# Expert stage: hidden-activation staging ring, gate-matrix store granularity, and the order of loads and stores on the sync queue

A Trainium2 kernel in raw Bass, reviewed for correctness before it was run.

## The reference

~~~python
import math
import jax
import jax.numpy as jnp
from jax import lax
import numpy as np
D_MODEL = 1024
BATCH = 1
SEQ = 512
DEPTH = 2
N_A_LAYERS = DEPTH // 2
N_B_LAYERS = DEPTH - N_A_LAYERS
HEAD_DIM = 64
ROPE_DIMS = HEAD_DIM // 4
ROPE_THETA = 500000.0
NORM_EPS = 1e-5
Q_BLOCK = 128
DIFF_HEADS = 6
DIFF_V_DIM = 2 * HEAD_DIM
DIFF_QK_WIDTH = DIFF_HEADS * 2 * HEAD_DIM
DIFF_V_WIDTH = DIFF_HEADS * DIFF_V_DIM
MEM_TOKENS = 256
MEM_HEADS = 4
MEM_Q_WIDTH = MEM_HEADS * HEAD_DIM
DIL_GROUPS = ((128, 1), (512, 4), (2048, 16))
DIL_HEADS = 12
DIL_BLOCK = 128
DIL_QK_WIDTH = len(DIL_GROUPS) * DIL_HEADS * HEAD_DIM
A_IN_WIDTH = 2 * DIFF_QK_WIDTH + DIFF_V_WIDTH + MEM_Q_WIDTH
B_IN_WIDTH = DIL_QK_WIDTH + MEM_Q_WIDTH
MIX_OUT_WIDTH = DIFF_V_WIDTH + MEM_Q_WIDTH
PEER_HEADS = 8
PEER_N_KEYS = 128
PEER_N_EXPERTS = PEER_N_KEYS ** 2
PEER_TOPK = 16
PEER_QUERY_DIM = 256
PEER_HALF = PEER_QUERY_DIM // 2
PEER_CHUNK = 128
kernel_name = "hybrid_diffattn_dilated_peer_yoco"
def rmsnorm(x, g):
    xf = x.astype(jnp.float32)
    y = xf * lax.rsqrt(jnp.mean(xf * xf, axis=-1, keepdims=True) + NORM_EPS)
    return (y * g.astype(jnp.float32)).astype(x.dtype)
def rope_tables(seq):
    inv = ROPE_THETA ** (-jnp.arange(0, ROPE_DIMS, 2, dtype=jnp.float32) / ROPE_DIMS)
    ang = jnp.arange(seq, dtype=jnp.float32)[:, None] * inv[None, :]
    return jnp.cos(ang), jnp.sin(ang)
def partial_rope(t, cos, sin):
    half = ROPE_DIMS // 2
    rot = t[..., :ROPE_DIMS].astype(jnp.float32)
    x1, x2 = rot[..., :half], rot[..., half:]
    c = cos[None, :, None, :]
    s = sin[None, :, None, :]
    rotated = jnp.concatenate([x1 * c - x2 * s, x2 * c + x1 * s], axis=-1).astype(t.dtype)
    return jnp.concatenate([rotated, t[..., ROPE_DIMS:]], axis=-1)
def diff_attention(q, k, v, lam, subln_g, lambda_init):
    B, S = q.shape[0], q.shape[1]
    qh = q.reshape(B, S, DIFF_HEADS, 2, HEAD_DIM).transpose(0, 2, 3, 1, 4)
    kh = k.reshape(B, S, DIFF_HEADS, 2, HEAD_DIM).transpose(0, 2, 3, 1, 4)
    vh = v.transpose(0, 2, 1, 3)
    scale = HEAD_DIM ** -0.5
    kpos = jnp.arange(S)
    def block(i):
        qb = lax.dynamic_slice_in_dim(qh, i * Q_BLOCK, Q_BLOCK, axis=3)
        s = jnp.einsum('bhpqd,bhpkd->bhpqk', qb, kh).astype(jnp.float32) * scale
        qpos = i * Q_BLOCK + jnp.arange(Q_BLOCK)
        causal = kpos[None, :] <= qpos[:, None]
        p = jax.nn.softmax(jnp.where(causal, s, -jnp.inf), axis=-1)
        a = p[:, :, 0] - lam * p[:, :, 1]
        return jnp.einsum('bhqk,bhkd->bhqd', a.astype(v.dtype), vh)
    o = lax.map(block, jnp.arange(S // Q_BLOCK))
    o = o.transpose(1, 0, 3, 2, 4).reshape(B, S, DIFF_HEADS, DIFF_V_DIM)
    o = rmsnorm(o, subln_g) * (1.0 - lambda_init)
    return o.reshape(B, S, DIFF_V_WIDTH)
def memory_attention(q, mem_k, mem_v):
    B, S = q.shape[0], q.shape[1]
    s = jnp.einsum('bshd,bmhd->bhsm', q, mem_k).astype(jnp.float32) * HEAD_DIM ** -0.5
    p = jax.nn.softmax(s, axis=-1)
    o = jnp.einsum('bhsm,bmhd->bshd', p.astype(q.dtype), mem_v)
    return o.reshape(B, S, MEM_Q_WIDTH)
def dilated_branch(q, k, v, window, dilation):
    B, S, H, Dh = q.shape
    L = S // dilation
    n_steps = window // dilation
    nb = -(-L // DIL_BLOCK)
    Lp = nb * DIL_BLOCK
    def split(t):
        t = t.reshape(B, L, dilation, H, Dh).transpose(0, 2, 3, 1, 4)
        t = jnp.pad(t, ((0, 0), (0, 0), (0, 0), (0, Lp - L), (0, 0)))
        return t.reshape(B, dilation, H, nb, DIL_BLOCK, Dh)
    def with_prev(t):
        prev = jnp.pad(t[:, :, :, :-1], ((0, 0), (0, 0), (0, 0), (1, 0), (0, 0), (0, 0)))
        return jnp.concatenate([prev, t], axis=4)
    qb = split(q)
    kc = with_prev(split(k))
    vc = with_prev(split(v))
    s = jnp.einsum('bdhnqc,bdhnkc->bdhnqk', qb, kc).astype(jnp.float32) * HEAD_DIM ** -0.5
    qi = jnp.arange(DIL_BLOCK)[:, None]
    kj = jnp.arange(2 * DIL_BLOCK)[None, :]
    dist = qi + DIL_BLOCK - kj
    blk = jnp.arange(nb)[:, None, None]
    valid = (dist >= 0) & (dist <= n_steps) & ((blk > 0) | (kj >= DIL_BLOCK))
    s = jnp.where(valid, s, -jnp.inf)
    m = jnp.max(s, axis=-1, keepdims=True)
    e = jnp.exp(s - m)
    den = jnp.sum(e, axis=-1, keepdims=True)
    o = jnp.einsum('bdhnqk,bdhnkc->bdhnqc', (e / den).astype(v.dtype), vc)
    lse = (m + jnp.log(den))[..., 0]
    def merge(t):
        t = t.reshape((B, dilation, H, Lp) + t.shape[5:])[:, :, :, :L]
        t = jnp.moveaxis(t, 3, 1)
        return t.reshape((B, S, H) + t.shape[4:])
    return merge(o), merge(lse)
def dilated_mixture(q_all, k_all, v_all):
    B, S = q_all.shape[0], q_all.shape[1]
    outs, lses = [], []
    for g, (window, dilation) in enumerate(DIL_GROUPS):
        sl = slice(g * DIL_HEADS, (g + 1) * DIL_HEADS)
        o, lse = dilated_branch(q_all[:, :, sl], k_all[:, :, sl], v_all[:, :, sl], window, dilation)
        outs.append(o)
        lses.append(lse)
    alpha = jax.nn.softmax(jnp.stack(lses, axis=0), axis=0)
    o = jnp.sum(alpha[..., None] * jnp.stack(outs, axis=0).astype(jnp.float32), axis=0)
    return o.astype(q_all.dtype).reshape(B, S, DIL_HEADS * HEAD_DIM)
def peer(xn, w_q, sub_keys, u, v):
    B, S, D = xn.shape
    T = B * S
    xt = xn.reshape(T, D)
    q = (xt @ w_q).reshape(T, PEER_HEADS, 2, PEER_HALF)
    s = jnp.einsum('thpc,hpnc->thpn', q, sub_keys).astype(jnp.float32)
    s1, i1 = lax.top_k(s[:, :, 0], PEER_TOPK)
    s2, i2 = lax.top_k(s[:, :, 1], PEER_TOPK)
    cand = (s1[..., :, None] + s2[..., None, :]).reshape(T, PEER_HEADS, PEER_TOPK * PEER_TOPK)
    cidx = (i1[..., :, None] * PEER_N_KEYS + i2[..., None, :]).reshape(T, PEER_HEADS, PEER_TOPK * PEER_TOPK)
    top_s, top_j = lax.top_k(cand, PEER_TOPK)
    expert = jnp.take_along_axis(cidx, top_j, axis=-1)
    gate = jax.nn.softmax(top_s, axis=-1).astype(xn.dtype)
    n_chunks = T // PEER_CHUNK
    def chunk(args):
        xc, ec, gc = args
        h = jax.nn.gelu(jnp.einsum('cd,chkd->chk', xc, u[ec]), approximate=False)
        return jnp.einsum('chk,chkd->cd', gc * h, v[ec])
    out = lax.map(chunk, (xt.reshape(n_chunks, PEER_CHUNK, D),
                          expert.reshape(n_chunks, PEER_CHUNK, PEER_HEADS, PEER_TOPK),
                          gate.reshape(n_chunks, PEER_CHUNK, PEER_HEADS, PEER_TOPK)))
    return out.reshape(B, S, D)
def setup_inputs(seed: int = 0) -> dict:
    key = jax.random.key(seed)
    ks = jax.random.split(key, 18)
    f32 = jnp.float32
    def nrm(k, shape, scale):
        return jax.random.normal(k, shape, f32) * scale
    def gain(k, shape):
        return 1.0 + 0.02 * jax.random.normal(k, shape, f32)
    D = D_MODEL
    return {
        "x": nrm(ks[0], (BATCH, SEQ, D), 1.0),
        "mem": nrm(ks[1], (BATCH, MEM_TOKENS, D), 1.0),
        "norm_mix": gain(ks[2], (DEPTH, D)),
        "a_w_in": nrm(ks[3], (N_A_LAYERS, D, A_IN_WIDTH), D ** -0.5),
        "a_lambda": nrm(ks[4], (N_A_LAYERS, 4, HEAD_DIM), 0.1),
        "a_subln": gain(ks[5], (N_A_LAYERS, DIFF_V_DIM)),
        "b_w_in": nrm(ks[6], (N_B_LAYERS, D, B_IN_WIDTH), D ** -0.5),
        "norm_mem": gain(ks[7], (DEPTH, D)),
        "w_mem_kv": nrm(ks[8], (DEPTH, D, 2 * MEM_Q_WIDTH), D ** -0.5),
        "w_out": nrm(ks[9], (DEPTH, MIX_OUT_WIDTH, D), MIX_OUT_WIDTH ** -0.5),
        "norm_ffn": gain(ks[10], (DEPTH, D)),
        "peer_wq": nrm(ks[11], (DEPTH, D, PEER_HEADS * PEER_QUERY_DIM), D ** -0.5),
        "peer_keys": nrm(ks[12], (DEPTH, PEER_HEADS, 2, PEER_N_KEYS, PEER_HALF), PEER_HALF ** -0.5),
        "peer_u": nrm(ks[13], (DEPTH, PEER_N_EXPERTS, D), D ** -0.5),
        "peer_v": nrm(ks[14], (DEPTH, PEER_N_EXPERTS, D), PEER_TOPK ** -0.5),
        "shared_norm": gain(ks[15], (D,)),
        "shared_w_kv": nrm(ks[16], (D, 2 * DIL_QK_WIDTH), D ** -0.5),
        "final_norm": gain(ks[17], (D,)),
    }
def reference(x, mem, norm_mix, a_w_in, a_lambda, a_subln, b_w_in, norm_mem, w_mem_kv, w_out,
              norm_ffn, peer_wq, peer_keys, peer_u, peer_v, shared_norm, shared_w_kv, final_norm):
    B, S, D = x.shape
    M = mem.shape[1]
    n_dil = len(DIL_GROUPS) * DIL_HEADS
    cos, sin = rope_tables(S)
    shared_k = None
    shared_v = None
    for l in range(DEPTH):
        h = rmsnorm(x, norm_mix[l])
        mkv = (rmsnorm(mem, norm_mem[l]) @ w_mem_kv[l]).reshape(B, M, 2, MEM_HEADS, HEAD_DIM)
        if l < N_A_LAYERS:
            proj = h @ a_w_in[l]
            q, k, v, q_mem = jnp.split(
                proj, [DIFF_QK_WIDTH, 2 * DIFF_QK_WIDTH, 2 * DIFF_QK_WIDTH + DIFF_V_WIDTH], axis=-1)
            q = partial_rope(q.reshape(B, S, 2 * DIFF_HEADS, HEAD_DIM), cos, sin)
            k = partial_rope(k.reshape(B, S, 2 * DIFF_HEADS, HEAD_DIM), cos, sin)
            v = v.reshape(B, S, DIFF_HEADS, DIFF_V_DIM)
            lambda_init = 0.8 - 0.6 * math.exp(-0.3 * l)
            lp = a_lambda[l].astype(jnp.float32)
            lam = jnp.exp(jnp.sum(lp[0] * lp[1])) - jnp.exp(jnp.sum(lp[2] * lp[3])) + lambda_init
            mix = diff_attention(q, k, v, lam, a_subln[l], lambda_init)
        else:
            proj = h @ b_w_in[l - N_A_LAYERS]
            q_dil, q_mem = jnp.split(proj, [DIL_QK_WIDTH], axis=-1)
            q_dil = partial_rope(q_dil.reshape(B, S, n_dil, HEAD_DIM), cos, sin)
            mix = dilated_mixture(q_dil, shared_k, shared_v)
        mo = memory_attention(q_mem.reshape(B, S, MEM_HEADS, HEAD_DIM), mkv[:, :, 0], mkv[:, :, 1])
        x = x + jnp.concatenate([mix, mo], axis=-1) @ w_out[l]
        x = x + peer(rmsnorm(x, norm_ffn[l]), peer_wq[l], peer_keys[l], peer_u[l], peer_v[l])
        if l == N_A_LAYERS - 1:
            kv = (rmsnorm(x, shared_norm) @ shared_w_kv).reshape(B, S, 2, n_dil, HEAD_DIM)
            shared_k = partial_rope(kv[:, :, 0], cos, sin)
            shared_v = kv[:, :, 1]
    return rmsnorm(x, final_norm)
_drawn_inputs = setup_inputs
def setup_inputs(seed=0):
    import zlib
    import numpy as np
    out = dict(_drawn_inputs(seed))
    spreads = {}
    factors = {'a_lambda': 3.219,
     'norm_mem': 7.605,
     'shared_norm': 7.251,
     'final_norm': 8.28,
     'a_subln': 2.968,
     'norm_ffn': 2.975}
    for name, (base, spread) in spreads.items():
        noise = np.random.default_rng([zlib.crc32(name.encode()), seed]).standard_normal(out[name].shape)
        drawn = base * np.exp(spread * noise) if base else spread * noise
        out[name] = jnp.asarray(drawn.astype(out[name].dtype))
    for name, factor in factors.items():
        out[name] = (out[name] * factor).astype(out[name].dtype)
    return out
~~~

## The kernel before

This version passed the check below.

Parts that the change does not touch are left out, as marked.

~~~python
import itertools
import math
from contextlib import ExitStack
import numpy as np
import concourse.bass as bass
from concourse import mybir
F32 = mybir.dt.float32
F32R = mybir.dt.float32r
BF16 = mybir.dt.bfloat16
F16 = mybir.dt.float16
U32 = mybir.dt.uint32
ALU = mybir.AluOpType
ACT = mybir.ActivationFunctionType
AX = mybir.AxisListType
ds = bass.ds
P = 128
D = 1024
S = 512
M = 256
HD = 64
KC = D // P
TT = S // P
MT = M // P
EPS = 1e-5
ROPE_DIMS = HD // 4
THETA = 500000.0
DIFF_HEADS = 6
MEM_HEADS = 4
DIL_HEADS = 12
DIL = 4
WINDOW0 = 128
DIL2 = 16
LAMBDA_INIT = 0.8 - 0.6 * math.exp(0.0)
SCALE = HD ** -0.5
NEG = -1e30
PARTNER = [(i + ROPE_DIMS // 2) % ROPE_DIMS if i < ROPE_DIMS else i for i in range(32)]
HEADS = 8
TOPK = 16
NK = 128
LOWEST = -3.4e38
HC = 2
CH = 2 * HC
NCH = NK // CH
TB = 32
NTB = S // TB
NR = 4
NH = 3
READY = 2
AHEAD = 2
SVK = 2
SVW = 384
SVP = 5
SVN = KC // SVK
ROWS = [0, 1, 2, 6, 7, 3, 4, 5], [0, 1, 2, 3, 4, 6, 7, 5]
W_AHEAD = 2
O_AHEAD = 1, 2
TURNED = 3
# ... lines 58 to 85 left out
class Stage:
    def __init__(self, nc, name):
        self.nc, self.name, self.ctx, self.sems = nc, name, ExitStack(), []
    def sb(self, name, shape, dt=F32, side=None):
        return self.ctx.enter_context(self.nc.sbuf_tensor(f"{self.name}_{name}", shape, dt, side=side))
    def ps(self, name, shape, dt=F32):
        return self.ctx.enter_context(self.nc.psum_tensor(f"{self.name}_{name}", shape, dt))
    def sem(self, name):
        self.sems.append(self.nc.alloc_semaphore(f"{self.name}_{name}"))
# ... lines 95 to 210 left out
def dilated_stage(nc, name, ident, ident_b, masks, h, w_dram, gain, rope, v, mem, mem_dram, o, mix_dram, raw, next_w, merge):
    HALF = 2 * P
    LEAD = MT // 2
    PAIRS = DIL_HEADS // 2
    PAIR_TILES = LEAD + 6 * PAIRS
    TILES = PAIR_TILES + MT - LEAD
    KSTEPS = TILES * KC
    EARLY = 2
    UP = DIL
    DIL_END = EARLY + UP * PAIRS
    UNITS = DIL_END + EARLY
    LAST = EARLY + UP * (PAIRS - 1)
    DENSE = LAST + 2
    LATE = LAST + UP + 1
    W = HD + 2
# ... lines 226 to 244 left out
    with st.ctx:
# ... lines 246 to 287 left out
        def _(sp):
            def load(m):
                sp.dma_start(w[:, m % 2, :, :], w_dram[m]).then_inc(w_loaded[m % 2], 16)
            def store_near(i):
# ... lines 292 to 652 left out
def front_stage(nc, a, consts, x, gains, rstd, h, mem0, mem_dram, raw, next_w, split, warm):
    PIECE = KC * P
    PIECES = 8
    RP = NR
    RW = 6
    AHEAD_F = 3
    EARLY_F = 3
# ... lines 660 to 668 left out
    with Stage(nc, "front") as st:
# ... lines 670 to 701 left out
        with nc.Block() as block:
            @block.sync
            def _(sp):
                def load(q):
                    if q >= RP:
                        wait_w_lo(sp, q - RP)
# ... lines 708 to 721 left out
                for n in range(AHEAD):
                    wait_w_lo(sp, PIECES - RP + n)
                    sp.dma_start(raw[:, slot(n), :].rearrange("p (k f) -> p k f", k=KC), next_w[n])\
                        .then_inc(next_loaded[n], 16)
                sp.wait_ge(taken, 4)
                sp.dma_start(mem_dram, mem1[:, :, :, :]).then_inc(stored, 16)
                sp.wait_ge(stored, 16)
# ... lines 729 to 739 left out
            def _(pe):
# ... lines 741 to 761 left out
                def keys(layer, k):
                    pe.wait_ge(mem_lo_ready[layer], k + 1)
                    for m in range(MT):
                        n = 4 * layer + m
                        q = 4 * layer + m
                        if k == 0:
                            wait_w_lo(pe, q)
                            if layer:
                                pe.wait_ge(taken, n - 3)
                        for s, (u, b) in enumerate(((0, 0), (1, 0), (0, 1))):
                            mm = pe.matmul(bank[:, n % 4, 0:M], w[u][:, q % RW, k * P:(k + 1) * P],
# ... lines 773 to 776 left out
                def values(layer, t):
                    n = 4 * layer + 2 + t
                    if layer:
                        pe.wait_ge(taken, n - 3)
                    for k in range(KC):
                        q, at = 4 * layer + 2 + k // (KC // 2), k % (KC // 2) * M
# ... lines 783 to 870 left out
            def _(dve):
# ... lines 872 to 889 left out
                def take(n):
                    layer, kind, t = n // 4, n // 2 % 2, n % 2
                    to = mem0[kind][:, t, :] if layer else mem1[:, kind, t, :]
                    dve.wait_ge(summed, n + 1)
                    dve.tensor_copy(to, bank[:, n % 4, 0:M]).then_inc(taken, 1)
                dve.memset(warm[:, 1:2], 0.0).then_inc(zeroed, 1)
                dve.wait_ge(mem_loaded[0], 16)
# ... lines 897 to 961 left out
                dve.wait_ge(x_lo_ready, KC)
                dve.wait_ge(taken, 8)
def first_mix_stage(nc, name, ident, ident_b, causal, h, w_feat, w_tok, rope, mem, o, neg_lam, subln, raw, next_w, ss, split, warm):
    NA = DIFF_HEADS
    CW = NA * P // 2
    HALF = 2 * P
    LEAD = MT
    QMEM = 2 * NA
    ITEMS = [("mem", 0), ("mem", 1), ("q", 0), ("k", 0), ("v", 0, 0), ("q", 1), ("v", 0, 1), ("k", 1), ("v", 0, 2),
             ("v", 0, 3), ("q", 2), ("k", 2), ("q", 3), ("v", 1, 0), ("k", 3), ("v", 1, 1), ("q", 4), ("k", 4),
             ("v", 1, 2), ("v", 1, 3), ("q", 5), ("k", 5)]
    KSTEPS = len(ITEMS) * KC
    TILE_ITEMS = [i for i, item in enumerate(ITEMS) if item[0] != "v"]
    item_of = {item: i for i, item in enumerate(ITEMS)}
    PREP_AT = {1: [2], 2: [3, "v0"], 3: [4], 4: [5], 6: [6], 8: [7], 10: ["v1"], 11: [8], 12: [9], 13: [10], 15: [11],
               17: [12], 18: [13]}
    PREPS = [p for i in sorted(PREP_AT) for p in PREP_AT[i]]
# ... lines 979 to 981 left out
    UNITS = [("mem", u) for u in range(MEM_HEADS)] + [("diff", hd, t) for hd in range(NA) for t in range(TT)]
    NUNITS = len(UNITS)
    last_unit = {hd: max(n for n, u in enumerate(UNITS) if u[:2] == ("diff", hd)) for hd in range(NA)}
    QUOTA = [5, 5, 5, 6, 6, 7, 7, 7, 9, 7, 7, 8, 9, 6, 6, 6, 7, 5, 6, 6, 7, 6, 6, 5, 6]
    LAST = len(QUOTA) - 1
    EARLY_HEADS = NA - 3
    MEAN = last_unit[EARLY_HEADS - 1] + 4
    ENDING = NUNITS - 1
# ... lines 990 to 1004 left out
    with st.ctx:
# ... lines 1006 to 1045 left out
        def _(sp):
            def load(q):
                if q >= 2 * AHEAD:
                    sp.wait_ge(lo_ready, first_piece[q - 2] + 2)
# ... lines 1050 to 1239 left out
        def _(dve, follow):
# ... lines 1241 to 1283 left out
            def mean():
                at = slice(0, EARLY_HEADS)
                dve.wait_ge(squared, TT * EARLY_HEADS)
                dve.tensor_scalar(ss[:, at, :], ss[:, at, :], 1.0 / P, EPS, ALU.mult, ALU.add).then_inc(meaned, 1)
            def normalise():
                at = slice(0, EARLY_HEADS)
                dve.wait_ge(rooted, 1)
                step(dve.reciprocal(ss[:, at, :], ss[:, at, :]))
# ... lines 1292 to 1396 left out
def out_stage(nc, name, mixing, rows, ident, w_dram, q_dram, o, strided, o_gain, x_gain, x, rstd, h, ring, ss, merge, mix_dram, warm):
    HALF = D // 2
    BANKS = 4
    STRIDED_TO = DIL_HEADS * HD // P
    o_ahead = O_AHEAD[strided]
    HEADS_LEFT = range(DIFF_HEADS - 3, DIFF_HEADS)
    LEFT = slice(HEADS_LEFT[0], HEADS_LEFT[-1] + 1)
    PAIR = DIL_HEADS // 2 - 1
    W = HD + 2
# ... lines 1406 to 1409 left out
    with st.ctx:
# ... lines 1411 to 1438 left out
        def tokens(t):
            return slice(t * P, (t + 1) * P)
        def half(c):
            return slice(c * HALF, (c + 1) * HALF)
        def turn_o(pe, k):
            if k >= BANKS:
# ... lines 1445 to 1448 left out
            else:
                mixing.o_ready(pe, rows[k])
            at = slice(rows[k] * P, (rows[k] + 1) * P)
            for t in range(TT):
                mm = pe.transpose(o_place(k, t), o[:, t, at], ident[:, :])
# ... lines 1454 to 1676 left out
    block.sems, block.query_loaded = st.sems, [(loaded[r], 16 * loads(KC + r)) for r in range(NR)]
    block.turn_o, block.upper_w, block.upper_o, block.lower_w, block.lower_o = turn_o, upper_w, upper_o, lower_w, lower_o
    block.query_split, block.x_added, block.x_turned, block.BANKS = q_lo_ready, added, x_lo_ready, BANKS
    return block
NQ = 2 * HEADS
NU = NK
FRONT = NQ + NU
BLOCKS = FRONT + NK
RG = 6
TD = TT - 1
SD = TD * P
NTD = SD // TB
def peer_stage(nc, name, before, ident, iota16, iota2, h, ring, src, x, rstd, rows_of, drams, warm, final=None, after=None):
    BATCH = 8
    GROUP = 4
    HELD = 2
    PIECES = 2
    LIFT = 2.0 ** 15
    TILE_BATCHES = P // BATCH
    BATCHES = TD * TILE_BATCHES
    ROUTE_PIECES = 9
    FULL = 4
    CANDS = FULL * TOPK + (TOPK - FULL) * FULL
    HK = HEADS * TOPK
    HALF = D // 2
    PAIRS = HK
    PART = 32
    wq, keys, u_dram, v_dram = src
    u_rows, v_rows, gain_row = rows_of
    g_dram, h_dram, x_dram = drams
    x_hi, x_lo = h
    raw, hi, lo = ring
    LIST_END = NQ + 2
    route_step = [LIST_END, LIST_END + 8, LIST_END + 41, LIST_END + 74]
    def exp_clock(t):
        return route_step[t] + 6
    def turns_after(t):
# ... lines 1714 to 1721 left out
    place_at = {place_block(k): k for k in range(BATCHES)}
    store_at = {place_block(k) + 2: k // (TB // BATCH) for k in range(BATCHES)
                if k % (TB // BATCH) == TB // BATCH - 1}
    WEIGH0 = place_block(BATCHES - 1) + 4
    GROUP0 = BLOCKS - NH
    FETCH0 = LIST_END + 10
    LAG = 3
    def row_tenths(n):
# ... lines 1730 to 1733 left out
        if n < WEIGH0:
            return 14
        return 7 if n < FRONT + 4 * CH else 13
    row_sums = list(itertools.accumulate(row_tenths(n) for n in range(BLOCKS + LAG)))
    def taken_rows(n):
        return min(2 * PAIRS, row_sums[n] // 10)
    def fetched(n):
        return taken_rows(n + LAG)
    def rows_step(count):
        return next(n for n in range(BLOCKS) if taken_rows(n) >= count)
    SUM0 = rows_step(2 * PAIRS) + 2
    hidden_step = {rows_step(PART * (i + 1)): i for i in range(PAIRS // PART)}
    in_route = {s + i for s in route_step for i in range(ROUTE_PIECES)}
    def by_pool(m):
        return m >= READY and (m - 2 <= LIST_END + ROUTE_PIECES or m - 2 in in_route)
    pool_los = [0]
    for m in range(BLOCKS):
        pool_los.append(pool_los[-1] + by_pool(m))
    block = Program()
    st = Stage(nc, name)
    with st.ctx:
        xrow, gate0, hid0, act0, w0 = [st.sb(n, [P, w], side="right") for n, w in (
            ("xrow", D), ("gate0", PAIRS), ("hid0", PAIRS), ("act0", PAIRS), ("w0", PAIRS))]
        expert = st.sb("expert", [P, PAIRS], U32, side="right")
        grow = st.sb("grow", [P, RG, D], side="right")
        h_sb = st.sb("h_sb", [P, 2, SD])
        with Stage(nc, name + "r") as early:
            qT = early.sb("qT", [P, 2, S])
            keysT = early.sb("keysT", [P, NQ, NK])
            gbuf = [x[:, :, :].rearrange("p a b -> p (a b)").rearrange("p (j t) -> p j t", t=TB),
                    early.sb("gbuf", [P, NK, TB])[:, :, :]]
            rows = early.sb("rows", [P, 2, BATCH // 2, NK, 2], F16)
            same = early.sb("same", [P, BATCH // 2, NK, 2], F16)
            cols = early.sb("cols", [P, 2, PIECES, BATCH // 2, NK, 2], F16)
            places = early.sb("places", [P, 2, SD], F16)
            piece0 = early.sb("piece0", [P, SD])
            rounded = early.sb("rounded", [P, P], F16)
            low = early.sb("low", [P, SD], F16)
            best = early.sb("best", [P, TT, NQ, TOPK])
            best_at = early.sb("best_at", [P, TT, NQ, TOPK], U32)
            rest = early.sb("rest", [P, TT, NK])
            best_b = early.sb("best_b", [P, NQ, TOPK, 2], F16)
            place_b = early.sb("place_b", [P, 2, HK], F16)
            table = early.sb("table", [P, 2 * HEADS * CANDS])
# ... lines 1778 to 1788 left out
            gate = early.sb("gate", [P, HEADS, TOPK])
            gsum = early.sb("gsum", [P, HEADS])
            idle = early.sb("idle", [P, 1])
            gate_ps = early.ps("gate_ps", [P, 2, GROUP, NK])
            s_ps = early.ps("s_ps", [P, 2, TT, NK])
            h_ps = early.ps("h_ps", [P, 2, 512])
            t_ps = early.ps("t_ps", [P, 512])
        w_raw = st.sb("w_raw", [P, 2, CH, SD])
        g_sb = st.sb("g_sb", [P, 2, NTD, CH, TB])
        w_hi = st.sb("w_hi", [P, 2, CH, SD], F32R)
        w_lo = st.sb("w_lo", [P, 2, CH, SD], F32R)
        acc = st.sb("acc", [P, 2, D])
        junk = st.sb("junk", [P, D])
        ssq = st.sb("ssq", [P, TT, 2])
        diag = st.sb("diag", [P, TT, P])
        bank = st.ps("bank", [P, TD, 2, 512])
        turn_ps = st.ps("turn_ps", [P, 2, 512])
        loaded = [st.sem(f"loaded{r}") for r in range(NR)]
        h_stored = [st.sem(f"h_stored{r}") for r in range(2)]
        g_stored = [st.sem(f"g_stored{r}") for r in range(2)]
        h_loaded = [st.sem(f"h_loaded{r}") for r in range(2)]
        g_loaded = [st.sem(f"g_loaded{r}") for r in range(2)]
        gathered = [st.sem(f"gathered{r}") for r in range(RG)]
        y_stored = [st.sem(f"y_stored{t}") for t in range(TT)]
        (halves_done, x_squared, x_halved, x_meaned, x_rooted, x_inverted, diag_ready, x_turned, x_hi_ready, x_lo_ready,
         final_loaded, scaled, scaled_act, gained) = [st.sem(s) for s in (
             "halves_done", "x_squared", "x_halved", "x_meaned", "x_rooted", "x_inverted", "diag_ready", "x_turned",
             "x_hi_ready", "x_lo_ready", "final_loaded", "scaled", "scaled_act", "gained")]
        (hi_ready, lo_pool, lo_dve, summed, taken, keys_loaded, scored, listed, own, shift_done, exped, routed, turned,
         cut, done, equal, rows_ready, cols_ready, multiplied, g_moved, weighted, w_hi_ready, w_lo_ready, x_loaded,
         xrow_ready, indexed, used, hidden, weighed, added, gain_loaded, x_stored, first_cols) = [st.sem(s) for s in (
             "hi_ready", "lo_pool", "lo_dve", "summed", "taken", "keys_loaded", "scored", "listed", "own", "shift_done",
             "exped", "routed", "turned", "cut", "done", "equal", "rows_ready", "cols_ready", "multiplied", "g_moved",
             "weighted", "w_hi_ready", "w_lo_ready", "x_loaded", "xrow_ready", "indexed", "used", "hidden", "weighed",
             "added", "gain_loaded", "x_stored", "first_cols")]
        def block_source(n):
            if n < NQ:
# ... lines 1826 to 1828 left out
            j = n - FRONT
            return v_dram[chunk_source(j // CH), :, j % CH, :]
        def chunk_source(c):
            return (c + NCH - HELD) % NCH
        def half_of(t, c, s):
            return t[:, c % 2, HC * s:HC * (s + 1), :].rearrange("p b d -> p (b d)")
        def half(c):
            return slice(c * HALF, (c + 1) * HALF)
        def tokens(t):
            return slice(t * P, (t + 1) * P)
        def x_half_done(t, c):
            return 2 if t == 0 else 2 * t + c + 1
        def wait_lo(eng, n):
            if n < READY:
                eng.wait_ge(before.query_split, n + 1)
            elif by_pool(n):
                eng.wait_ge(lo_pool, pool_los[n + 1])
            else:
                eng.wait_ge(lo_dve, n + 1 - READY - pool_los[n + 1])
        @block.keep("sync")
        def _(sp):
            def load(n):
                wait_lo(sp, n - NR)
                sp.dma_start(raw[:, n % NR, :], block_source(n)).then_inc(loaded[n % NR], 16)
            def store_h(n):
                j = n - NQ
                sp.wait_ge(taken, n + 1)
                sp.dma_start(h_dram[j // CH, :, j % CH, :], h_sb[:, j % 2, :]).then_inc(h_stored[j % 2], 16)
            def store_g(b, part):
                sp.wait_ge(g_moved, (b + 1) * (TB // GROUP))
                at = slice(part * NK // 2, (part + 1) * NK // 2)
                sp.dma_start(g_dram[:, b, at, :], gbuf[b % 2][:, at, :]).then_inc(g_stored[b % 2], 16)
            def load_hidden(c):
                sp.wait_ge(w_lo_ready, 2 * (c - 1))
                at = chunk_source(c)
                for r in range(2):
                    sp.wait_ge(h_stored[r], 16 * (at + 1) * CH // 2)
                sp.dma_start(w_raw[:, c % 2, :, :], h_dram[at]).then_inc(h_loaded[c % 2], 16)
            def load_gates(c):
                if c < 2:
                    for r in range(2):
                        sp.wait_ge(g_stored[r], 32 * (NTD // 2))
                else:
                    sp.wait_ge(w_lo_ready, 2 * (c - 1))
                at = chunk_source(c) * CH
                sp.dma_start(g_sb[:, c % 2, :, :, :], g_dram[:, 0:NTD, at:at + CH, :])\
                    .then_inc(g_loaded[c % 2], 16)
            sp.wait_ge(before.x_added, 2 * TT)
            sp.dma_start(grow[:, 0, :], gain_row).then_inc(gain_loaded, 16)
            sp.dma_start(keysT[:, :, :], keys).then_inc(keys_loaded, 16)
            sp.dma_start(x_dram, x[:, :, :]).then_inc(x_stored, 16)
            for n in range(BLOCKS + 1):
                if NQ < n <= FRONT - HELD * CH:
                    store_h(n - 1)
                if n + NR < BLOCKS:
                    load(n + NR)
                if n in store_at:
                    store_g(store_at[n], 0)
                if n - 1 in store_at:
                    store_g(store_at[n - 1], 1)
                for c in range(2):
                    if n == WEIGH0 + 2 * c + 1:
                        load_gates(c)
                if n >= FRONT and (n - FRONT) % CH == 0 and (n - FRONT) // CH + 2 < NCH:
                    load_hidden((n - FRONT) // CH + 2)
                    load_gates((n - FRONT) // CH + 2)
                if n == SUM0 + 1 and after is not None:
                    sp.wait_ge(used, 2 * PAIRS)
                    after().load_first(sp)
                if n == FRONT + 8:
                    sp.dma_start(x[:, :, :], x_dram).then_inc(x_loaded, 16)
                if n == FRONT + 40 and final is not None:
                    sp.wait_ge(used, PAIRS)
                    sp.dma_start(xrow[:, :], final[0]).then_inc(final_loaded, 16)
            if final is not None:
                for t in range(TT):
                    sp.wait_ge(scaled, t + 1)
                    if t:
# ... lines 1907 to 1911 left out
        def _(pool):
# ... lines 1913 to 1916 left out
            def fetch(g):
# ... lines 1918 to 1924 left out
                pool.indirect_dma_start(out=grow[:, g % RG, :], out_offset=None, in_=table,
                                        in_offset=bass.IndirectOffsetOnAxis(ap=expert[:, at:at + 1], axis=0))\
                    .then_inc(gathered[g % RG], 16)
            for n in range(BLOCKS):
                if n + 2 < BLOCKS and by_pool(n + 2):
                    lower(n + 2)
                for g in range(fetched(n - 1), fetched(n)):
                    fetch(g)
        @block.keep("tensor")
        def _(pe):
            def product(n, half):
                if half == 0:
                    wait_lo(pe, n)
                    if n >= 2:
                        pe.wait_ge(taken, n - 1)
                first = 0 if n < NQ else P
                if n == 0:
                    first = S // 2
                for k in range(KC // 2 * half, KC // 2 * (half + 1)):
                    if n == 0 and k % 2 == 0:
                        pe.wait_ge(before.x_turned, (TT - 1) * before.BANKS + k // 2 + 1)
                    at = slice(k * P, (k + 1) * P)
                    for s, (a, b) in enumerate(((hi, x_hi), (lo, x_hi), (hi, x_lo))):
                        mm = pe.matmul(h_ps[:, n % 2, first:S], a[:, n % NH, at], b[:, k, first:S],
                                       start=(k == 0 and s == 0), stop=(k == KC - 1 and s == 2))
                if half:
                    mm.then_inc(summed, 1)
            def first_query():
# ... lines 1953 to 1955 left out
                for k in range(KC):
                    at = slice(k * P, (k + 1) * P)
                    for s, (a, b) in enumerate(((hi, x_hi), (lo, x_hi), (hi, x_lo))):
                        pe.matmul(h_ps[:, 0, 0:S // 2], a[:, 0, at], b[:, k, 0:S // 2],
                                  start=(k == 0 and s == 0), stop=(k == KC - 1 and s == 2))
            def scores(hp):
                pe.wait_ge(taken, hp + 1)
                if hp == 0:
                    pe.wait_ge(keys_loaded, 16)
# ... lines 1965 to 1990 left out
            def values(n):
                j = n - FRONT
                c, b = j // CH, j % CH
                if b % HC == 0:
                    pe.wait_ge(w_lo_ready, 2 * c + b // HC + 1)
                wait_lo(pe, n)
                for t in range(TD):
                    if j == 0 and t == TD - 1:
                        pe.wait_ge(taken, FRONT)
                    for s, (w, v) in enumerate(((w_hi, hi), (w_hi, lo), (w_lo, hi))):
                        for half in range(2):
                            mm = pe.matmul(bank[:, t, half, :], w[:, c % 2, b, t * P:(t + 1) * P],
                                           v[:, n % NH, half * HALF:(half + 1) * HALF],
                                           start=j == 0 and s == 0, stop=j == NK - 1 and s == 2)
                mm.then_inc(summed, 1)
            before.tensor(pe, first_query)
# ... lines 2007 to 2016 left out
            def last_values(t, c, n):
# ... lines 2018 to 2020 left out
                for s, (w, v) in enumerate(((w_hi, hi), (w_hi, lo), (w_lo, hi))):
                    mm = pe.matmul(bank[:, t, c, :], w[:, j // CH % 2, j % CH, tokens(t)], v[:, n % NH, half(c)],
                                   start=False, stop=j == NK - 1 and s == 2)
                if n == BLOCKS - 1:
                    mm.then_inc(halves_done, 1)
            def turn_x(t):
# ... lines 2027 to 2034 left out
            for n in range(FRONT, GROUP0):
                values(n)
            assert (GROUP0 - FRONT) // CH == (BLOCKS - 1 - FRONT) // CH
            assert (GROUP0 - FRONT) % CH <= HC
            pe.wait_ge(w_lo_ready, 2 * NCH)
            for t in range(TD):
                for c in range(2):
                    for n in range(GROUP0, BLOCKS - 1):
                        last_values(t, c, n)
                    if t or c:
                        if t == 0:
                            last_values(t, 0, BLOCKS - 1)
                        last_values(t, c, BLOCKS - 1)
                    if final is None and t and c == 0:
                        turn_x(t - 1)
# ... lines 2050 to 2054 left out
        def _(act):
            def upper(n):
                if n >= NR:
                    act.wait_ge(loaded[n % NR], 16 * (n // NR))
                else:
                    act.wait_ge(*before.query_loaded[n])
                if n >= NH:
                    act.wait_ge(summed, n - NH + 1)
                act.activation(hi[:, n % NH, :], raw[:, n % NR, :], ACT.Copy).then_inc(hi_ready, 1)
            def take(n):
                act.wait_ge(summed, n + 1)
                if n < NQ:
                    if n >= 2:
                        act.wait_ge(scored, n - 1)
                    act.activation(qT[:, n % 2, :], h_ps[:, n % 2, :], ACT.Copy).then_inc(taken, 1)
                    return
                j = n - NQ
                if j >= NU - HELD * CH:
                    at = j - (NU - HELD * CH)
                    act.activation(w_raw[:, at // CH, at % CH, :], h_ps[:, n % 2, P:S], ACT.Gelu).then_inc(taken, 1)
                    return
                if j >= 2:
                    act.wait_ge(h_stored[j % 2], 16 * (j // 2))
                act.activation(h_sb[:, j % 2, :], h_ps[:, n % 2, P:S], ACT.Gelu).then_inc(taken, 1)
            def gate_exp(t):
                act.wait_ge(shift_done, t + 1)
                act.activation(gate[:, :, :], shifted[:, :, :], ACT.Exp).then_inc(exped, 1)
                act.activation(warm[:, t:t + 1], ident[:, 0:1], ACT.Gelu)
            def hidden_part(i):
                act.wait_ge(used, PART * (i + 1))
                at = slice(PART * i, PART * (i + 1))
                act.activation(act0[:, at], hid0[:, at], ACT.Gelu).then_inc(hidden, 1)
            def weigh_columns(k):
                if k % TILE_BATCHES == 0:
                    act.wait_ge(done, k // TILE_BATCHES + 1)
                act.wait_ge(equal, k + 1)
                if k >= 2:
                    act.wait_ge(multiplied, (k - 1) * BATCH)
                for v in range(BATCH):
                    at = k * BATCH + v
                    ins = act.activation(cols[:, k % 2, 0, v // 2, :, v % 2], same[:, v // 2, :, v % 2], ACT.Copy,
                                         scale=piece0[:, at:at + 1])
                ins.then_inc(first_cols, 1)
            def move_gates(k):
                for q in range(k * (BATCH // GROUP), (k + 1) * (BATCH // GROUP)):
                    b, at = q // (TB // GROUP), q % (TB // GROUP)
                    if at == 0 and b == 0:
                        act.wait_ge(xrow_ready, 1)
                        act.wait_ge(x_stored, 16)
                    if at == 0 and b >= 2:
                        act.wait_ge(g_stored[b % 2], 32 * (b // 2))
                    act.wait_ge(multiplied, GROUP * (q + 1))
                    act.activation(gbuf[b % 2][:, :, GROUP * at:GROUP * (at + 1)].rearrange("p j t -> p t j"),
                                   gate_ps[:, q % 2, :, :], ACT.Copy, scale=1.0 / LIFT).then_inc(g_moved, 1)
            def upper_w(c):
                if c >= 2:
                    act.wait_ge(summed, FRONT + CH * (c - 1))
                for s in range(2):
                    act.wait_ge(weighted, 2 * c + s + 1)
                    act.activation(half_of(w_hi, c, s), half_of(w_raw, c, s), ACT.Copy).then_inc(w_hi_ready, 1)
            def x_squares(t):
                for c in range(2):
                    act.wait_ge(added, x_half_done(t, c))
                    if t or c:
                        act.wait_ge(x_squared, 2 * t + c)
                    act.activation(junk[:, half(c)], x[:, t, half(c)], ACT.Square,
                                   accum_out=ssq[:, t, c:c + 1]).then_inc(x_squared, 1)
            def x_root(t):
                act.wait_ge(x_meaned, t + 1)
# ... lines 2124 to 2129 left out
            def upper_x(t):
                for b in range(2):
                    act.wait_ge(x_turned, 2 * t + b + 1)
                    act.activation(x_hi[:, 4 * b:4 * b + 4, tokens(t)],
                                   turn_ps[:, b, :].rearrange("p (f j) -> p f j", j=P),
                                   ACT.Copy).then_inc(x_hi_ready, 1)
            for n in range(BLOCKS):
                if 1 <= n <= FRONT:
                    take(n - 1)
                if n + 2 < BLOCKS:
                    upper(n + 2)
                for t in range(TT):
# ... lines 2142 to 2151 left out
                if n == FRONT + 2:
                    upper_w(1)
                if n > FRONT and (n - FRONT) % CH == 0 and (n - FRONT) // CH + 1 < NCH:
                    upper_w((n - FRONT) // CH + 1)
                if n == SUM0:
                    act.activation(warm[:, TT:TT + 1], ident[:, 0:1], ACT.Sqrt)
# ... lines 2158 to 2173 left out
        def _(dve):
# ... lines 2175 to 2198 left out
            def route(t):
                step.mark(dve.tensor_copy(best_b[:, :, :, :],
                                          best_at[:, t, :, :].unsqueeze(3).broadcast_to([P, NQ, TOPK, 2])))
                for first, n_a, n_b in ((0, FULL, TOPK), (FULL, TOPK - FULL, FULL)):
                    at = slice(0, FULL * TOPK) if first == 0 else slice(FULL * TOPK, CANDS)
                    shape = [P, HEADS, n_a, n_b]
                    step.mark(dve.tensor_tensor(
# ... lines 2206 to 2270 left out
                else:
                    step(dve.tensor_tensor(gate0[:, :].rearrange("p (h k) -> p h k", k=TOPK), gate[:, :, :], share,
                                           ALU.mult))
                    step(dve.scalar_tensor_tensor(out=index_f[:, :], in0=pick[:, 0, :], scalar=float(NK),
                                                  in1=pick[:, 1, :], op0=ALU.mult, op1=ALU.add))
                    dve.tensor_copy(expert[:, :], index_f[:, :]).then_inc(indexed, 1)
                yield
            def cut_gates(t):
                dve.wait_ge(turned, t)
                at, gates = slice((t - 1) * P, t * P), t_ps[:, 2 * P:3 * P]
                before = (t - 1) * 3
                if t > 1:
# ... lines 2283 to 2289 left out
                dve.scalar_tensor_tensor(out=low[:, at], in0=gates, scalar=LIFT, in1=rounded[:, :], op0=ALU.mult,
                                         op1=ALU.subtract).then_inc(done, 1)
            wide = [P, BATCH // 2, NK, 2]
            iota = iota2[:, :, :].unsqueeze(1).broadcast_to(wide)
            def per_token(t, k):
# ... lines 2295 to 2329 left out
            def weigh_rows(i):
                at = slice(PART * i, PART * (i + 1))
                dve.wait_ge(hidden, i + 1)
                dve.tensor_tensor(w0[:, at], act0[:, at], gate0[:, at], ALU.mult).then_inc(weighed, 1)
            def weigh(c):
                if c < HELD:
                    dve.wait_ge(taken, FRONT - (HELD - 1 - c) * CH)
                else:
                    dve.wait_ge(h_loaded[c % 2], 16 * (c // 2))
                dve.wait_ge(g_loaded[c % 2], 16 * (c // 2 + 1))
                for s in range(2):
                    at = slice(HC * s, HC * (s + 1))
                    part = w_raw[:, c % 2, at, :].rearrange("p b (n t) -> p b n t", t=TB)
                    dve.tensor_tensor(part, part, g_sb[:, c % 2, :, at, :].rearrange("p n b t -> p b n t"),
                                      ALU.mult).then_inc(weighted, 1)
            def lower_w(c, s):
# ... lines 2346 to 2389 left out
            def lower_x(t):
                for b in range(2):
                    dve.wait_ge(x_hi_ready, 2 * t + b + 1)
                    to = slice(4 * b, 4 * b + 4)
                    dve.tensor_tensor(x_lo[:, to, tokens(t)], turn_ps[:, b, :].rearrange("p (f j) -> p f j", j=P),
                                      x_hi[:, to, tokens(t)].bitcast(F32), ALU.subtract).then_inc(x_lo_ready, 1)
# ... lines 2396 to 2398 left out
            for hp in range(NQ):
                first_lists(hp)
            for n in range(LIST_END, BLOCKS):
                if n + 2 < BLOCKS and not by_pool(n + 2):
                    lower(n + 2)
                for t in range(TT):
# ... lines 2405 to 2422 left out
                if n in (FRONT + 2, FRONT + 3):
                    lower_w(1, n - FRONT - 2)
                c, i = (n - FRONT) // CH, (n - FRONT) % CH
                if n >= FRONT and c + 2 < NCH and i == 3:
                    weigh(c + 2)
# ... lines 2428 to 2435 left out
                if after is not None and SUM0 + 6 <= n < SUM0 + 6 + KC:
                    after().lower(dve, 0, n - SUM0 - 6)
            assert SUM0 + 6 + KC <= BLOCKS
            for t in range(1, TT):
                add_halves(t)
# ... lines 2441 to 2448 left out
    block.sems, block.x_added, block.x_lo_ready, block.raw_free = st.sems, added, x_lo_ready, lambda eng, r: wait_lo(
        eng, BLOCKS - NR + r)
    return block
def layer_block(nc, mixing, mixed, experts, shared=None):
# ... lines 2453 to 2487 left out
def trunk(nc, a, out):
    with ExitStack() as ctx:
        def sb(name, shape, dt=F32):
            return ctx.enter_context(nc.sbuf_tensor(name, shape, dt))
# ... lines 2492 to 2494 left out
        iota_row = sb("iota_row", [P, P])
        iota2 = sb("iota2", [P, NK, 2], F16)
        cos = sb("cos", [P, S])
        sin = sb("sin", [P, S])
# ... lines 2499 to 2506 left out
        ctx.enter_context(nc.sbuf_tensor("right_pad", [P, 120], F32, side="right"))
        x_dram = nc.dram_tensor("stream", (P, TT, D), F32).ap()
        g_dram = nc.dram_tensor("gates", (P, NTD, NK + 2, TB), F32).ap()
        h_dram = nc.dram_tensor("hiddens", (NCH, P, CH, SD), F32).ap()
        mix_dram = nc.dram_tensor("near", (DIL_HEADS // 2, S, 2 * (HD + 2)), F32).ap()
        mem_dram = nc.dram_tensor("mem_kv", (P, 2, MT, M), F32).ap()
# ... lines 2513 to 2519 left out
        def peer(layer, ring, before, final=None, after=None):
            src = (a[f"w_peer_q{layer}"], a[f"keys{layer}"], a[f"u{layer}"], a[f"v{layer}"])
            return peer_stage(nc, f"p{layer}", before, ident, iota_row[:, 0:TOPK], iota2, h, ring, src, x, rstd,
                       (a[f"u_rows{layer}"], a[f"v_rows{layer}"], a[f"ffn{layer}"].broadcast_to([P, D])), (g_dram, h_dram, x_dram),
                       warm[:, 4 + 6 * layer:10 + 6 * layer], final, after)
        h = [ctx.enter_context(nc.sbuf_tensor("h" + part, [P, KC, S], F32R, side="right")) for part in ("_hi", "_lo")]
# ... lines 2526 to 2551 left out
        with Stage(nc, "layer1") as st:
            mem = (st.sb("mem_kT", [P, MT, M], side="right"), st.sb("mem_v", [P, MT, M], side="right"))
            NT = 3 * DIL_HEADS * HD // P
            W = HD + 2
# ... lines 2556 to 2574 left out
def shape_constants():
# ... lines 2576 to 2593 left out
    return {
        "c_ident": np.eye(P, dtype=f4),
        "c_iota": np.tile(np.arange(P, dtype=f4)[None, :], (P, 1)), "c_cos": cos, "c_sin": sin,
# ... lines 2597 to 2635 left out
def kernel(**inputs):
# ... lines 2637 to 2640 left out
    args = {k: nc.dram_tensor("in_" + k, v.shape, mybir.dt.from_np(v.dtype), kind="ExternalInput").ap()
            for k, v in arrays.items()}
    out = nc.dram_tensor("out_0", (S, D), F32, kind="ExternalOutput").ap()
# ... lines 2644 to 2647 left out
~~~

## The change

The change gives the hidden activations of the expert stage a staging ring of `HB = 4` slots instead of two, so the scalar engine waits less on stores to DRAM. Each gate buffer is written to DRAM in `GATE_PARTS = 4` smaller pieces spread over four blocks, which shortens the time any one store holds the DMA engines. On the sync queue the weight load for a block is issued one block earlier and ahead of that block's stores. The matrix stream should then stall less often.

~~~diff
--- before.py
+++ after.py
@@ -1691,8 +1691,10 @@
     GROUP = 4
     HELD = 2
     PIECES = 2
     LIFT = 2.0 ** 15
+    HB = 4
+    GATE_PARTS = 4
     TILE_BATCHES = P // BATCH
     BATCHES = TD * TILE_BATCHES
     ROUTE_PIECES = 9
     FULL = 4
@@ -1755,9 +1757,9 @@
         xrow, gate0, hid0, act0, w0 = [st.sb(n, [P, w], side="right") for n, w in (
             ("xrow", D), ("gate0", PAIRS), ("hid0", PAIRS), ("act0", PAIRS), ("w0", PAIRS))]
         expert = st.sb("expert", [P, PAIRS], U32, side="right")
         grow = st.sb("grow", [P, RG, D], side="right")
-        h_sb = st.sb("h_sb", [P, 2, SD])
+        h_sb = st.sb("h_sb", [P, HB, SD])
         with Stage(nc, name + "r") as early:
             qT = early.sb("qT", [P, 2, S])
             keysT = early.sb("keysT", [P, NQ, NK])
             gbuf = [x[:, :, :].rearrange("p a b -> p (a b)").rearrange("p (j t) -> p j t", t=TB),
@@ -1803,9 +1805,9 @@
         diag = st.sb("diag", [P, TT, P])
         bank = st.ps("bank", [P, TD, 2, 512])
         turn_ps = st.ps("turn_ps", [P, 2, 512])
         loaded = [st.sem(f"loaded{r}") for r in range(NR)]
-        h_stored = [st.sem(f"h_stored{r}") for r in range(2)]
+        h_stored = [st.sem(f"h_stored{r}") for r in range(HB)]
         g_stored = [st.sem(f"g_stored{r}") for r in range(2)]
         h_loaded = [st.sem(f"h_loaded{r}") for r in range(2)]
         g_loaded = [st.sem(f"g_loaded{r}") for r in range(2)]
         gathered = [st.sem(f"gathered{r}") for r in range(RG)]
@@ -1852,23 +1854,23 @@
                 sp.dma_start(raw[:, n % NR, :], block_source(n)).then_inc(loaded[n % NR], 16)
             def store_h(n):
                 j = n - NQ
                 sp.wait_ge(taken, n + 1)
-                sp.dma_start(h_dram[j // CH, :, j % CH, :], h_sb[:, j % 2, :]).then_inc(h_stored[j % 2], 16)
+                sp.dma_start(h_dram[j // CH, :, j % CH, :], h_sb[:, j % HB, :]).then_inc(h_stored[j % HB], 16)
             def store_g(b, part):
                 sp.wait_ge(g_moved, (b + 1) * (TB // GROUP))
-                at = slice(part * NK // 2, (part + 1) * NK // 2)
+                at = slice(part * NK // GATE_PARTS, (part + 1) * NK // GATE_PARTS)
                 sp.dma_start(g_dram[:, b, at, :], gbuf[b % 2][:, at, :]).then_inc(g_stored[b % 2], 16)
             def load_hidden(c):
                 sp.wait_ge(w_lo_ready, 2 * (c - 1))
                 at = chunk_source(c)
-                for r in range(2):
-                    sp.wait_ge(h_stored[r], 16 * (at + 1) * CH // 2)
+                for r in range(HB):
+                    sp.wait_ge(h_stored[r], 16 * (at + 1) * CH // HB)
                 sp.dma_start(w_raw[:, c % 2, :, :], h_dram[at]).then_inc(h_loaded[c % 2], 16)
             def load_gates(c):
                 if c < 2:
                     for r in range(2):
-                        sp.wait_ge(g_stored[r], 32 * (NTD // 2))
+                        sp.wait_ge(g_stored[r], 16 * GATE_PARTS * (NTD // 2))
                 else:
                     sp.wait_ge(w_lo_ready, 2 * (c - 1))
                 at = chunk_source(c) * CH
                 sp.dma_start(g_sb[:, c % 2, :, :, :], g_dram[:, 0:NTD, at:at + CH, :])\
@@ -1876,17 +1878,17 @@
             sp.wait_ge(before.x_added, 2 * TT)
             sp.dma_start(grow[:, 0, :], gain_row).then_inc(gain_loaded, 16)
             sp.dma_start(keysT[:, :, :], keys).then_inc(keys_loaded, 16)
             sp.dma_start(x_dram, x[:, :, :]).then_inc(x_stored, 16)
+            load(NR)
             for n in range(BLOCKS + 1):
+                if n + 1 + NR < BLOCKS:
+                    load(n + 1 + NR)
                 if NQ < n <= FRONT - HELD * CH:
                     store_h(n - 1)
-                if n + NR < BLOCKS:
-                    load(n + NR)
-                if n in store_at:
-                    store_g(store_at[n], 0)
-                if n - 1 in store_at:
-                    store_g(store_at[n - 1], 1)
+                for part in range(GATE_PARTS):
+                    if n - part in store_at:
+                        store_g(store_at[n - part], part)
                 for c in range(2):
                     if n == WEIGH0 + 2 * c + 1:
                         load_gates(c)
                 if n >= FRONT and (n - FRONT) % CH == 0 and (n - FRONT) // CH + 2 < NCH:
@@ -2072,11 +2074,11 @@
                 if j >= NU - HELD * CH:
                     at = j - (NU - HELD * CH)
                     act.activation(w_raw[:, at // CH, at % CH, :], h_ps[:, n % 2, P:S], ACT.Gelu).then_inc(taken, 1)
                     return
-                if j >= 2:
-                    act.wait_ge(h_stored[j % 2], 16 * (j // 2))
-                act.activation(h_sb[:, j % 2, :], h_ps[:, n % 2, P:S], ACT.Gelu).then_inc(taken, 1)
+                if j >= HB:
+                    act.wait_ge(h_stored[j % HB], 16 * (j // HB))
+                act.activation(h_sb[:, j % HB, :], h_ps[:, n % 2, P:S], ACT.Gelu).then_inc(taken, 1)
             def gate_exp(t):
                 act.wait_ge(shift_done, t + 1)
                 act.activation(gate[:, :, :], shifted[:, :, :], ACT.Exp).then_inc(exped, 1)
                 act.activation(warm[:, t:t + 1], ident[:, 0:1], ACT.Gelu)
@@ -2101,9 +2103,9 @@
                     if at == 0 and b == 0:
                         act.wait_ge(xrow_ready, 1)
                         act.wait_ge(x_stored, 16)
                     if at == 0 and b >= 2:
-                        act.wait_ge(g_stored[b % 2], 32 * (b // 2))
+                        act.wait_ge(g_stored[b % 2], 16 * GATE_PARTS * (b // 2))
                     act.wait_ge(multiplied, GROUP * (q + 1))
                     act.activation(gbuf[b % 2][:, :, GROUP * at:GROUP * (at + 1)].rearrange("p j t -> p t j"),
                                    gate_ps[:, q % 2, :, :], ACT.Copy, scale=1.0 / LIFT).then_inc(g_moved, 1)
             def upper_w(c):
~~~

## The check

The check is the build for the chip, then a run in the instruction-level simulator with its race detector on. The run must end, and the outputs must be finite and agree with the reference within bounds. The ways it can end:

A. it passes
B. a data race: two accesses to the same memory (SBUF, PSUM or DRAM) that nothing orders, a PSUM bank conflict among them
C. a semaphore race: a wait that different increments can meet, or an increment or clear that is not ordered with a wait and can change what the wait sees
D. deadlock or hang: instructions wait on each other for ever, whether the build finds the cycle, the simulator stops, or the run times out
E. NaN or inf turns up in an output or on the way
F. wrong values: finite, but they differ from the reference by more than the check allows
G. a read of memory that was never written or still holds another tile's data, or an access out of bounds
H. the build refuses the kernel: no space, an operand or instruction that the hardware rules do not allow, or a check of the builder such as low-precision accumulation
I. the chip stops the program with an error

## The review, before the run

**Hidden ring `h_sb` (ACT writes, SP's DMA reads).**
- Stores run for `NQ < n <= FRONT - HELD * CH`, that is n-1 = 16..135 and j = 0..119. This gives 30 stores per slot, or 480 on each `h_stored[r]`.
- `take` waits for `h_stored[j % HB]` at `16 * (j // HB)`. At j = 4 that is 16, the store of j = 0; at j = 119 it is 464, the store of j = 115. The counts are exact.
- A slot's next store follows `taken`, which follows this wait. At most one DMA per semaphore is in flight, so no wait can be met by the wrong increment.
- `load_hidden` waits for `16 * (at + 1) * CH // HB` = 16(at+1) on all four slots. Chunk `at` holds j = 4at..4at+3, one store per slot. The largest `at` is 29, giving 480, which is reached.

**Gate stores.**
- `slice(part * NK // GATE_PARTS, ...)` gives 0:32, 32:64, 64:96 and 96:128, so the whole buffer is covered.
- With `NTD` = 12, each parity has 6 buffers × 4 parts × 16 = 384. This equals `16 * GATE_PARTS * (NTD // 2)`.
- The reuse wait `16 * GATE_PARTS * (b // 2)` means all parts of b-2 and earlier. Buffer b's stores cannot start before that wait, because `store_g` needs `g_moved`.
- The last part is issued at `place_block(BATCHES - 1) + 5`. `load_gates(0)` runs at `WEIGH0 + 1`, the same iteration, and stands later in the loop body. The wait is therefore issued after the store it needs, with no iteration to spare.
- `g_sb` reuses early-stage space, where `gbuf[1]` lies by the visible sizes. Both `g_stored` totals are awaited before the load.

**Deadlock through late part 3.**
- `move_gates(4b)` needs part 3 of buffer b-2, issued at SP iteration p = `place_block(4b-5) + 5`.
- `place_at` is keyed by block, so batches must have distinct blocks. If they increase, p ≤ `place_block(4b)`.
- Before its gate store, SP iteration p needs `store_h(p-1)`, hence ACT's `take(p-1)` at the start of ACT iteration p. `move_gates(4b)` should come in ACT iteration `place_block(4b)` or later, after that take. No cycle follows.

**Deadlock through the moved load.**
- `load(n + 1 + NR)` now waits for lo(n+1) before the other work of SP iteration n.
- lo(n+1) is made in DVE or Pool iteration n-1, from hi(n+1) in ACT iteration n-1. ACT's `take(n-2)`, just before it, needs the store of block n-6, issued at SP iteration n-5.
- The values phase has slack. `weigh(c + 2)` at DVE iteration FRONT+4c+3 needs SP iteration FRONT+4c, which needs only DVE iteration FRONT+4c-1.
- `load_first` at `SUM0 + 1` precedes its use from `SUM0 + 5` on.
- Load coverage is NR by the call before the loop, then NR+1..BLOCKS-1, each once. `wait_lo(sp, n - NR)` still protects each raw slot.

**Other points checked.** DRAM shapes, dtypes and arithmetic are unchanged. Every visible use of `h_stored` and `g_stored` was converted. PSUM access is untouched.

**Space and aliasing: the place that deserves the least trust.** `h_sb` grows by 2 × 384 × 4 = 3072 bytes per partition, before `early`.
- The Trainium skill's SBUF page gives about 208 KiB usable per partition. Storing x to DRAM so it can serve as `gbuf[0]` suggests the stage is tight. The visible tensors alone come to very roughly 190 KiB, and several allocations are not shown.
- Within the stage, early and late tensors shift together, so their overlap is unchanged.
- Against the previous stage, `keysT` moves up by 3 KiB and is written right after `before.x_added`. It could land on something the out stage still uses for its normalisation.
- qT and the list buffers are written only after products that consume the finished `x_hi` and `x_lo`, so they look safe.
- Four extra semaphores over two layers should fit, though the total is not visible.

The logic closes on counts and order. What remains is layout that cannot be read here.

A 0.68, B 0.09, C 0.02, D 0.06, E 0.01, F 0.02, G 0.02, H 0.09, I 0.01

Forecast: A

## The result

The version passed the check. It also gave the right result on a Trainium2 chip.

## Which parts matter

Each of these was run through the same check:

- the change without its part at lines 1856 to 1859 (from `sp.dma_start(h_dram[j // CH, :, j % CH, :], h_sb[:, j % 2, :]).then_in`) of the kernel before: was refused by the build ("IndexError: slice (Some(128), Some(192), None) for dimension 2 is out of range [0, 130] for [128, 12, 130, 32] /   line 2456, in layer_block: @block.sync /   line 2460, in _: experts.sync(sp)")
- the change without its part at lines 1864 to 1870 (from `for r in range(2):`) of the kernel before: failed with a data race ("RaceCondition: Single-core race (core 0) / READ(gates) without proper synchronization with prior op WRITE(gates) that updates p0_g_stored1 to 384, but this READ only waited on p0_g_stored1 >= 320. Both are SDMA packets (numbered per (queue, engine) ring, over the whole run, in the order their producers registered them): prior is packets on HWDGE queue of SP (qSPDynamicHW) engines 0,1,2,3,4,5,6,7,8,9,10,11,12,13,14,15 (#350 on engine 0); current is packets on HWDGE queue of SP (qSPDynamicHW) engines 0,1,2,3,4,5,6,7,8,9,10,11,12,13,14,15 (#351 on engine 0)")
- the change without its part at lines 2076 to 2105 (from `if j >= 2:`) of the kernel before: read memory that it had not written, or went out of bounds ("RuntimeError: Attempt to read data for sbuf tensor p0_h_sb (id: 72) accessed memory that's potentially conflicting with /   - layer0_mem_v (line 90, ")

## Why

**Hidden ring.** ACT writes `h_sb[:, j % HB, :]`, SP stores that slot, and ACT may rewrite it only after `act.wait_ge(h_stored[j % HB], 16 * (j // HB))`. Stores run over j = 0..119, so each of the four semaphores ends at 30 × 16 = 480. The wait at j = 119 asks for 464, which the store of j = 115 reaches. `load_hidden` asks for `16 * (at + 1) * CH // HB` = 16(at + 1), at most 480.

Both sides must use one modulus. With the ACT part left at two slots, the run stopped on a read of `p0_h_sb` whose bytes conflict with `layer0_mem_v`. ACT then filled only slots 0 and 1, and j = 2, stored at SP iteration n = 19, is the first to read slot 2. ACT's wait at j = 4 would next have asked for 32 on `h_stored[0]`, where only j = 0's 16 had been counted. That hang is not run.

**Gate pieces.** `NK // GATE_PARTS` cuts 128 rows into four pieces of 32. With the old slice kept and four parts, part 2 is rows 128 to 192 of a `g_dram` that has 130. The build refused it with exactly those numbers. The same part also held SP's store of the hidden ring, whose effect that run did not reach.

**Gate totals.** Each parity has 6 buffers × 4 parts × 16 = 384, and `load_gates` waits for `16 * GATE_PARTS * (NTD // 2)` = 384. With the old `32 * (NTD // 2)` = 192 the run failed with a data race: the read knew only `p0_g_stored1 >= 320` while the last write brings it to 384.

The 320 matches ACT's wait for buffer 11, 16 × 4 × 5, which SP inherits through `g_moved`. So on `g_stored1` buffer 11's own stores were uncovered. ACT's wait for buffer 10, on `g_stored0`, also stops at 320; the message names only a write of buffer 11. The write and the read were neighbours on one queue, #350 and #351 on engine 0, and the queue did not order them.

The same left-out part would have made `load_hidden` ask for 32(at + 1). That is 512 at `at` = 15, above the 480 that ever arrives. This is not run, since the race came first.

Four stores of one buffer share one semaphore, but no wait asks for a partial count. When ACT waits for `16 * GATE_PARTS * (b // 2)`, buffer b has issued no store, because `store_g` needs `g_moved`. The total asked for is the largest then possible.

**Placing the last piece.** Part 3 of the last buffer is issued at `place_block(BATCHES - 1) + 5`. `load_gates(0)` comes at `WEIGH0 + 1`, the same SP iteration, later in the body. A fifth part would stand after the wait that needs it, on the same engine, and SP would wait for itself. This is not run.

**Moved load.** `load(NR)` before the loop and `load(n + 1 + NR)` inside it issue blocks 4..BLOCKS-1 once each. In SP iteration n the load waits for lo(n+1), ahead of `store_h(n - 1)`. The matching hi is made in ACT iteration n-1, after `take(n - 2)`, which needs the store of block n-6, issued in SP iteration n-5. So along this chain no hidden store held back by the load is needed to release it. For the gate stores there is the review's argument, with its condition on `place_block`.

**Not settled.** No run takes out the moved load, the gate reuse wait or the larger allocation alone. For these there is the whole version's pass and the code.

## On a chip

The version also gave the right result on a Trainium2 chip, as the result states, so for correctness the simulator's pass was confirmed there. The Trainium skill's page "DMA: Bandwidth & Descriptors" says a shared queue does not order a later DMA's read after an earlier DMA's write, so the full semaphore totals matter on the chip as well. Nothing shown says whether the change made the kernel faster.

## The review in hindsight

The forecast was right. The deciding steps were the counts: 480 per hidden slot, 384 per gate parity, and the check that "Every visible use of `h_stored` and `g_stored` was converted." The left-out runs broke at the gate slice, which the review also worked out, at the gate total in `load_gates`, and at ACT's slot index.

The second decisive step was placing the last gate piece and `load_gates(0)` in the same SP iteration, with the store first.

The place it trusted least, space and aliasing, held. The build found room, and the race detector reported nothing on memory the longer `h_sb` displaced. One run shows that `h_sb` does share bytes with the earlier `layer0_mem_v`, so memory is reused across stages; it does not show the overlap the review named, of `keysT` with the out stage.

Its argument on late gate pieces rests on the condition "If they increase", about `place_block`, whose body is left out. It stated the condition openly, which was fair.

## What to carry to other kernels

When a ring's depth changes, convert the writer's slot, the reader's slot, the reuse wait and the consumer's total together, then compute the last value of each semaphore and compare it with the largest wait. When a store is split into pieces, recompute its slice bounds and every completion total: here an old slice was refused by the build, and an old total became a data race. Do not count on two DMAs being neighbours on one queue to order a write before a read; wait for the full count.
